# A change to a kernel

A Trainium2 kernel in raw Bass. Each change is traced through the code before it is run; then its result is given, and at the end why.

## The inputs

From the reference program:

~~~python
D_MODEL = 1024
BATCH = 1
SEQ = 512
DEPTH = 2
GRID_W = 64
CTX_LEN = 256
NORM_EPS = 1e-6
ROPE_BASE = 10000.0
N_MOD = 6
MLA_HEADS = 8
MLA_Q_LORA = 384
MLA_KV_LORA = 256
MLA_NOPE = 64
MLA_ROPE = 32
MLA_V = 64
MLA_WIDTH = MLA_HEADS * MLA_V
MLA_SCALE = (MLA_NOPE + MLA_ROPE) ** -0.5
ATTN_Q_BLOCK = 128
POOL_WINDOWS = (2, 4, 8, 16)
POOL_GROUPS = 4
POOL_GROUP_DIM = 128
POOL_WIDTH = POOL_GROUPS * POOL_GROUP_DIM
SWA_Q_HEADS = 8
SWA_KV_HEADS = 2
SWA_HEAD_DIM = 64
SWA_WINDOW = 128
SWA_BLOCK = 128
SWA_WIDTH = SWA_Q_HEADS * SWA_HEAD_DIM
SWA_SCALE = SWA_HEAD_DIM ** -0.5
N_BRANCHES = 3
IN_SPLITS = (MLA_Q_LORA, MLA_KV_LORA, MLA_ROPE, POOL_WIDTH, SWA_Q_HEADS * SWA_HEAD_DIM, SWA_KV_HEADS * SWA_HEAD_DIM, SWA_KV_HEADS * SWA_HEAD_DIM, N_BRANCHES * D_MODEL)
IN_OFFSETS = tuple(sum(IN_SPLITS[:j]) for j in range(len(IN_SPLITS) + 1))
IN_WIDTH = IN_OFFSETS[-1]
N_EXPERTS = 64
TOP_K = 8
N_GROUPS = 8
TOPK_GROUPS = 4
D_EXPERT = 256
D_SHARED = 256
~~~

The reference program's inputs, by name, type and shape:

~~~text
x: float32 [1, 512, 1024]
c: float32 [1, 1024]
ctx: float32 [1, 256, 1024]
c_ctx: float32 [1024]
w_mod: float32 [2, 1024, 6144]
b_mod: float32 [2, 6144]
g_mix: float32 [2, 1024]
g_ffn: float32 [2, 1024]
w_in: float32 [2, 1024, 5024]
g_mla_q: float32 [2, 384]
g_mla_kv: float32 [2, 256]
w_mla_uq: float32 [2, 384, 768]
w_mla_ukv: float32 [2, 256, 1024]
w_pool: float32 [2, 4, 128, 128]
pool_scale: float32 [2, 512]
swa_sink: float32 [2, 8]
w_br_mla: float32 [2, 512, 1024]
w_br_pool: float32 [2, 512, 1024]
w_br_swa: float32 [2, 512, 1024]
w_out: float32 [2, 1024, 1024]
w_router: float32 [2, 1024, 64]
router_bias: float32 [2, 64]
w_exp_gate: float32 [2, 64, 1024, 256]
w_exp_up: float32 [2, 64, 1024, 256]
w_exp_down: float32 [2, 64, 256, 1024]
w_sh_gate: float32 [2, 1024, 256]
w_sh_up: float32 [2, 1024, 256]
w_sh_down: float32 [2, 256, 1024]
g_final: float32 [1024]
~~~

## The kernel

This version passes the check below. Parts that the changes do not touch are left out, as marked.

~~~python
from contextlib import ExitStack
import concourse.bass as bass
from concourse import mybir
F32, F32R, BF16, I32 = mybir.dt.float32, mybir.dt.float32r, mybir.dt.bfloat16, mybir.dt.int32
ALU, ACT, AX = mybir.AluOpType, mybir.ActivationFunctionType, mybir.AxisListType
P = 128
D, DEPTH, SEQ, CTX = 1024, 2, 512, 256
DK = D // P
TOK = CTX + SEQ
NT, CT = TOK // P, CTX // P
EPS = 1e-6
QL, KVL, ROPE, POOLW, SWQ, SWKV = 384, 256, 32, 512, 512, 128
OFF_CQ, OFF_CKV, OFF_U, OFF_QS, OFF_KS, OFF_G = 0, 384, 672, 1184, 1696, 1952
HEADS, NOPE, VD, HD = 8, 64, 64, 64
# ... lines 15 to 30 left out
NVEC = 73
# ... lines 32 to 40 left out
def active(l):
    return list(range(NT)) if l < DEPTH - 1 else list(range(CT, NT))
# ... lines 43 to 46 left out
class Job:
    def __init__(self, kind, args, drain, slot, fill, count):
        self.kind, self.args, self.drain, self.slot, self.fill, self.count = kind, args, drain, slot, fill, count
def make_plan():
    jobs, names, panels = [], {}, []
    counts = {"act": 0, "dve": 0}
    def add(kind, *args, drain=None, panel=None):
        if drain is None:
            jobs.append(Job(kind, args, None, None, None, None))
            return
        counts[drain] += 1
        n = counts["act"] + counts["dve"]
        job = Job(kind, args, drain, (n - 1) % 3, n, counts[drain])
        jobs.append(job)
        names[(kind,) + args] = job
        for p in (panel if isinstance(panel, list) else [panel] if panel else []):
            if not panels or all(q[0] != p for q in panels):
                panels.append([p, job])
            for q in panels:
                if q[0] == p:
                    q[1] = job
    def modulation(l, p, *between):
        add("modr", l, p, drain="act", panel=("mod", l, p))
        for kind, args, kw in between:
# ... lines 71 to 79 left out
    def attention(l, br):
        items = [(t, h) for t in active(l) for h in range(HEADS)]
        late = []
        stacked = [("stack", l)] if br == "s" else None
        add("S", l, br, 0, drain="act" if br == "m" else "dve", panel=stacked)
        for i in range(len(items) + 2):
            if l == 0 and i in {"m": (3, 8, 13, 17), "s": (16,)}[br]:
                more_modulation()
            if i + 1 < len(items):
                add("S", l, br, i + 1, drain="act" if br == "m" else "dve", panel=stacked)
# ... lines 90 to 99 stand in the diff
    add("cvec", drain="act")
    for l in range(DEPTH):
        add("vec", l, drain="dve")
    for p in range(4):
        modulation(0, p)
    for l in range(DEPTH):
        A = active(l)
# ... lines 107 to 127 left out
        add("ks", l, drain="act", panel=("ks", l))
        add("vs", l, drain="act", panel=("ks", l))
# ... lines 130 to 178 left out
def build(nc, x, c, ctx, c_ctx, w_mod, b_mod, g_mix, g_ffn, w_in, g_mla_q, g_mla_kv, w_mla_uq, w_mla_ukv, w_pool,
# ... lines 180 to 188 left out
    with ExitStack() as stack:
        def sb(name, n, dt=F32, rows=P):
            return stack.enter_context(nc.sbuf_tensor(name, [rows, n], dt))
        def sem(name):
            return stack.enter_context(nc.semaphore(name))
# ... lines 194 to 199 left out
        HT = region("region_h", 6144)
        Q = region("region_q", 6144)
        K = region("region_k", 6336)
        VY = region("region_v", 6144)
        C = region("region_c", 4608)
# ... lines 205 to 210 left out
        ident = cst("ident")
# ... lines 212 to 216 left out
        AB = sb("AB", DEPTH * 32)
# ... lines 218 to 220 left out
        key = sb("key", 3 * E)
        over = sb("over", E * (MAXB - 1))
        best = sb("best", 8)
        place = sb("place", NT * 8, I32)
        choices = sb("choices", NT * 8, I32)
        rt = sb("rt", 6 * E)
        rsm = sb("rsm", 64)
        Mb = sb("Mb", NT * E, BF16)
        onesb, trib = sb("onesb", P, BF16), sb("trib", P, BF16)
        nbb, Gb = sb("nbb", 2, BF16), sb("Gb", TABN, BF16)
        endc = sb("endc", 16)
        tab = sb("tab", 2 * TABN + 8, I32, 1)
        idx_in, idx_out = sb("idx_in", 4, I32), sb("idx_out", 2, I32)
# ... lines 234 to 240 stand in the diff
            ("region_x", 6144), ("region_q", 6144), ("region_h", 6144), ("region_v", 6144), ("region_c", 4608),
            ("ring", RING * SLOT)))
        h_hi = XA_r.rearrange("p (k n) -> p k n", k=DK)
        h_lo = HT_r.rearrange("p (k n) -> p k n", k=DK)
        y_hi, y_lo = ({b: v.rearrange("p (c n) -> p c n", c=4) for b, v in parts.items()} for parts in (
# ... lines 246 to 250 left out
        XT = XA[:].rearrange("p (t d) -> p t d", t=NT)
# ... lines 252 to 257 left out
        def modrow(l, p):
            return VY[:, 4096:4608] if (l, p) < (0, 7) else C[:, 4096:4608]
# ... lines 260 to 264 left out
        QT = Q[:].rearrange("p (h n) -> p h n", h=HEADS)
        KT = K[:, 0:6144].rearrange("p (h n) -> p h n", h=HEADS)
        V = VY[:, 0:3072].rearrange("p (t n) -> p t n", t=NT)
        Ym = VY[:, 3072:6144].rearrange("p (c n) -> p c n", c=4)
        cs_m = VY[:, 3072:4096].rearrange("p (a n) -> p a n", a=2)
        cs_s = VY[:, 0:1024].rearrange("p (a n) -> p a n", a=2)
        Ys = VY[:, 0:3072].rearrange("p (c n) -> p c n", c=4)
# ... lines 272 to 279 stand in the diff
        VS = K[:, 5568:6336].rearrange("p (t n) -> p t n", t=NT)
        U = K[:, 0:4 * UW].rearrange("p (c n) -> p c n", c=4)
        UT = K[:, 4 * UW:6 * UW].rearrange("p (c n) -> p c n", c=2)
        MG = K[:, 0:6144].rearrange("p (k n) -> p k n", k=DK)
        SG = C[:, 0:1536].rearrange("p (a n) -> p a n", a=2)
        mtmp = C[:, 1536:3072].rearrange("p (a n) -> p a n", a=2)
# ... lines 286 to 288 left out
        fb = C[:, 0:2048].rearrange("p (a n) -> p a n", a=2)
        junk = C[:, 2048:3072]
        otmp = C[:, 3072:4096]
# ... lines 292 to 304 left out
        PS = stack.enter_context(nc.psum_tensor("ps", [P, 4096], F32))
        slot = [PS[:, 1024 * i:1024 * i + 1024] for i in range(3)]
        OB = [PS[:, 3072:3584], PS[:, 3584:4096]]
# ... lines 308 to 310 left out
        s_con, s_vec, s_mask = sem("s_con"), sem("s_vec"), sem("s_mask")
        s_vecs = [sem(f"s_vecs{l}") for l in range(DEPTH)]
        s_panel = [sem(f"s_panel{i}") for i in range(RING)]
        filled = sem("filled")
        drained = {"act": sem("drained_act"), "dve": sem("drained_dve")}
        s_x, s_xs, s_xr = sem("s_x"), sem("s_xs"), sem("s_xr")
        s_csm, s_css = sem("s_csm"), sem("s_css")
        ssq_ready, var_ready, rstd_ready, xn_ready = sem("ssq_ready"), sem("var_ready"), sem("rstd_ready"), sem("xn_ready")
# ... lines 319 to 325 stand in the diff
        piece_high, piece_low = sem("piece_high"), sem("piece_low")
        q_stacked, k_stacked = [sem("q_high"), sem("q_low")], [sem("k_high"), sem("k_low")]
        u_zero, pooled = sem("u_zero"), sem("pooled")
        x_new, f_ready, s_h = sem("x_new"), sem("f_ready"), [sem("s_h0"), sem("s_h1")]
        w_ready, s_w = sem("w_ready"), [sem("s_w0"), sem("s_w1")]
        sh_silu, sh_ready, s_sh = sem("sh_silu"), sem("sh_ready"), [sem("s_sh0"), sem("s_sh1")]
        setup_dve, s_zero, tab_ready = sem("setup_dve"), sem("s_zero"), sem("tab_ready")
        s_turns = sem("s_turns")
        cT_zero = sem("cT_zero")
        s_row, s_hz, s_acc1, sink_neg = sem("s_row"), sem("s_hz"), sem("s_acc1"), sem("sink_neg")
        s_comb, combined, s_out = [sem(f"s_comb{i}") for i in range(NT)], sem("combined"), sem("s_out")
        s_gfin, fin_ready = sem("s_gfin"), sem("fin_ready")
        loops_done, layer_done = sem("loops_done"), sem("layer_done")
        L = [{n: sem(f"{n}_{l}") for n in ("wgu0", "wgu1", "wgu2", "wgu3", "wdn0", "wdn1", "wdn2", "wdn3",
# ... lines 340 to 343 left out
        s_choice, s_empty, placed = sem("s_choice"), sem("s_empty"), sem("placed")
        chain = {e: [sem(f"chain_{e}"), 0] for e in ("act", "dve", "pool")}
        def step(e, eng, ins):
            chain[e][1] += 1
            ins.then_inc(chain[e][0], 1)
            eng.wait_ge(chain[e][0], chain[e][1])
        def after(eng, *name):
            j = names[name]
            eng.wait_ge(drained[j.drain], j.count)
        def full(l, kind):
            return l < DEPTH - 1 or kind in ("ckv", "kr", "ks")
        def pview(ps, everything, rows=P):
# ... lines 356 to 367 left out
        def key_tiles(l, br, i):
            return [k // P + j for _, k, n in attn(l, br, i)[3] for j in range(n // P)]
        def exp_no(l, i):
            return (HEADS * NT if l else 0) + i + 1
        def tile_no(l, br, t):
            return (2 * NT if l else 0) + (len(active(l)) if br == "s" else 0) + active(l).index(t)
# ... lines 374 to 433 left out
        def _(sp):
# ... lines 435 to 487 left out
            def load_panel(n):
                key, _ = panels[n]
                if n >= RING:
                    sp.wait_ge(filled, panels[n - RING][1].fill)
                for at, ks, src in panel_parts(key):
                    w = src.shape[2]
                    dst = ring[:, SLOT * (n % RING) + at:SLOT * (n % RING) + at + ks * w]
                    sp.dma_start(dst.rearrange("p (k n) -> p k n", k=ks), src).then_inc(s_panel[n % RING], 16)
# ... lines 496 to 507 left out
            for l in range(DEPTH):
# ... lines 509 to 512 left out
                sp.wait_ge(filled, names["yT", l, "m", NT - 1].fill)
                sp.dma_start(cs_s, rope_swa).then_inc(s_css, 16)
                load_until(("wo", l, 1))
                sp.wait_ge(filled, names["b", l, 3, 2, 1].fill)
# ... lines 517 to 526 left out
                sp.wait_ge(filled, names["o", l, A[-1]].fill)
# ... lines 528 to 549 left out
                sp.wait_ge(filled, names["sd", l, A[-1]].fill)
# ... lines 551 to 580 left out
        def _(pe):
            mm = nc.tensor.matmul
# ... lines 583 to 602 left out
            def weights2(l, what, col, n):
                i0, per = {"ks": (0, 2), "qs": (4, 1), "u": (12, 1)}[what]
                pe.wait_ge(piece_low, PIECES * l + {"ks": 4, "qs": 12, "u": 20}[what])
                out_ = []
                for k in range(DK):
                    _, at, high = split_piece(l, i0 + k // per)
                    c = 256 * (k % 2) * (per - 1) + col
                    out_.append((high[:, c:c + n], ring_r[:, at + c:at + c + n]))
                return out_
            def turn(ps, tiles):
# ... lines 613 to 619 stand in the diff
                n_blocks = pe.value_load(tab[0:1, 2 * TABN:2 * TABN + 1], min_val=1, max_val=max_blocks(l))
                def turn_tokens(s, gathered):
                    pe.wait_ge(sl[f"gat{s}"], gathered)
                    v = xg[s][:, 0:D].rearrange("s (p k) -> s k p", k=DK)
                    turn(m_tr, [(k * P, v[:, k, :]) for k in range(DK)]).then_inc(sl["tr_done"], 1)
                def gate_up(w, turns, n):
# ... lines 626 to 629 left out
                    for k in range(DK):
                        last = mm(m_gu[s], xgT[:, s, k, :], wgu[w][:, :, k, :], start=k == 0, stop=k == DK - 1)
                    last.then_inc(sl["gu_done"], 1)
                def turn_hidden(s, n):
                    pe.wait_ge(sl["h_ready"], n + 1)
                    hv = hb[:, s, :].rearrange("s (p c) -> s c p", c=2)
                    turn(m_h, [(cc * P, hv[:, cc, :]) for cc in range(2)]).then_inc(sl["hT_done"], 1)
# ... lines 637 to 662 left out
            for job in jobs:
                kind, a = job.kind, job.args
                if job.drain:
                    ps = slot[job.slot]
                    if len(fills) >= 3:
                        pe.wait_ge(drained[fills[-3].drain], fills[-3].count)
# ... lines 669 to 737 left out
                elif kind == "S":
# ... lines 739 to 753 left out
                    for at, key, n in parts:
                        if br == "m":
                            last = mm(ps[:, at:at + n], QT[0:96, h, t * P:t * P + P], KT[0:96, h, key:key + n], start=True, stop=True)
                            continue
                        for low in range(2):
                            last = mm(ps[:, at:at + n], QQ[:, h, t * P:t * P + P], keys2(l)[:, low, h // 4, key:key + n],
                                      start=low == 0, stop=low == 1)
                elif kind == "T":
                    l, br, i = a
                    if br == "m":
                        after(pe, "S", l, br, i)
                    else:
                        pe.wait_ge(exp_ready, exp_no(l, i))
                    n = len(key_tiles(l, br, i))
                    last = turn(ps, [(j * P, Pb[:, i % 2, j * P:j * P + P]) for j in range(n)])
# ... lines 769 to 791 stand in the diff
                    src = QS[a[1] % 2] if kind == "qsp" else KS
                    last = mm(ps[:, 0:SEQ], cst("perm16"), src[:, CTX:TOK], start=True, stop=True)
                elif kind == "vs":
                    w = weights2(a[0], "ks", SWKV, SWKV)
                    for t in range(NT):
# ... lines 797 to 810 left out
                elif kind in ("g", "b"):
                    l, n2, b, cc = a
                    buf = panel(("merge", l, n2, b))
                    if kind == "g":
# ... lines 815 to 818 left out
                        for k0, piece in gate_weights(i):
                            for k in range(piece.shape[1] // 256):
                                lo = at + 256 * (k0 + k)
                                w.append((piece[:, 256 * k + cc * P:256 * k + cc * P + P], ring_r[:, lo:lo + P]))
                        for col, tok, n in [(0, 0, TOK // 2), (512, TOK // 2, TOK // 2)] if full(l, kind) else [(0, CTX, SEQ)]:
                            last = project3(ps[:, col:col + n], w, rows2(tok, n))
                    elif b == 0:
                        w = chunks(buf[:, 2048:3072], 4, 256)
                        if n2 == cc == 0:
                            after(pe, "yT", l, "m", NT - 1)
                        last = project(ps, [w[:, k, cc * P:cc * P + P] for k in range(4)], [Ym[:, k, :] for k in range(4)],
                                       full(l, kind))
                    else:
                        pe.wait_ge(y_low, 8 * l + 4 * b)
                        pe.wait_ge(w_low, GATE_PANELS * l + gate_panel(l, n2, b) + 1)
                        at = SLOT * (panel_no["merge", l, n2, b] % RING) + cc * P
                        w = [(ring_r[:, at + 3072 + 256 * k:at + 3072 + 256 * k + P],
                              ring_r[:, at + 2048 + 256 * k:at + 2048 + 256 * k + P]) for k in range(4)]
# ... lines 837 to 839 left out
                elif kind == "bc":
                    l, which, s = a
                    pe.wait_ge(setup_dve, 2 * l + 2)
                    for k in range(DK):
                        last = mm(ps[:, k * P:k * P + P], column(l, which, s, k).broadcast_to([P, P]), ident,
# ... lines 845 to 902 left out
                elif kind == "moe":
                    for before in fills[-3:]:
                        pe.wait_ge(drained[before.drain], before.count)
                    moe(a[0])
                    loop_end(pe)
                if job.drain:
                    last.then_inc(filled, 1)
        @block.scalar
        def _(act):
            A_ = nc.scalar.activation
            def copy(o, i):
                return A_(o, i, ACT.Copy)
            def copy_scaled(o, i, factor):
                return A_(o, i, ACT.Copy, scale=factor)
            def moe(l):
# ... lines 918 to 920 left out
                def tokens(s, count):
                    act.wait_ge(sl["tr_done"], count)
                    copy(xgT[:, s, 0:4, :], m_tr[:, 0:512].rearrange("p (k s) -> p k s", k=4)).then_inc(sl["xgT_a"], 1)
                def silu(s, count):
                    act.wait_ge(sl["gu_done"], count)
# ... lines 926 to 930 left out
                with act.Fori(0, max_turns(l) // UNROLL) as m:
                    with act.If(UNROLL * m < n_blocks):
                        for r in range(UNROLL):
                            n, s = UNROLL * m + r + 1, (r + 1) % 2
                            with act.If(n < n_blocks):
                                silu(s, n + 1)
                            with act.If(n + 1 < n_blocks):
                                tokens(1 - s, n + 2)
                            with act.If(n <= n_blocks):
# ... lines 940 to 945 stand in the diff
                    act.wait_ge(filled, names["yT", l, "s", NT - 1].fill)
                for k0, piece in gate_weights(i):
                    ins = copy(piece, ring[:, at + 256 * k0:at + 256 * k0 + piece.shape[1]])
                if gate_key(l, i)[3]:
                    ins = copy(ring_r[:, at + 3072:at + 4096], ring[:, at + 2048:at + 3072])
                ins.then_inc(w_high, 1)
            for job in jobs:
                kind, a, ps = job.kind, job.args, slot[job.slot] if job.drain else None
# ... lines 954 to 959 stand in the diff
                        ins = A_(HT[:, t * D:t * D + D], XT[:, t, :], ACT.Square, accum_out=ssq[:, t:t + 1])
                    ins.then_inc(ssq_ready, 1)
                    act.wait_ge(var_ready, norm_no(l, 0))
                    A_(rstd[:, 0:NT], ssq[:, 0:NT], ACT.Sqrt).then_inc(rstd_ready, 1)
                if kind == "pm" and a[1] == 0:
                    weights_high(l, 0)
                if mine:
                    act.wait_ge(filled, job.fill)
# ... lines 968 to 970 left out
                elif kind == "modr":
                    last = copy(modrow(*a), ps[:, 0:512])
# ... lines 973 to 994 left out
                elif kind == "krp":
                    act.wait_ge(roped, roped_no(l, "k"))
                    for h in range(HEADS):
                        ins = copy(KT[64:96, h, :], kr)
                    ins.then_inc(rope_copied, 1)
# ... lines 1000 to 1002 left out
                elif kind == "qrp":
                    j = a[1]
                    act.wait_ge(roped, roped_no(l, j))
                    for h in range(4 * j, 4 * j + 4):
                        ins = copy(sview(QT[64:96, h, :], full(l, kind)),
                                   sview(qr[32 * (h % 4):32 * (h % 4) + 32, j, :], full(l, kind)))
                    ins.then_inc(rope_copied, 1)
# ... lines 1010 to 1016 left out
                elif kind == "S":
# ... lines 1018 to 1020 left out
                    g = tile_no(l, br, t)
                    if br == "m":
                        act.wait_ge(max_ready, max_no(l, i))
                    else:
                        after(act, "S", l, br, i)
                    if br == "m":
                        last = A_(Pb[:, i % 2, 0:w], ps[:, 0:w], ACT.Exp, scale=-1.0, bias=nb[:, 8 * (g % 2) + h:8 * (g % 2) + h + 1],
                                  accum_out=den[:, 8 * (g % 2) + h:8 * (g % 2) + h + 1])
                    else:
                        A_(Pb[:, i % 2, 0:w], Pb[:, i % 2, 0:w], ACT.Exp, scale=-1.0, bias=nb[:, 8 * (g % 2) + h:8 * (g % 2) + h + 1],
                           accum_out=den[:, 8 * (g % 2) + h:8 * (g % 2) + h + 1]).then_inc(exp_ready, 1)
                        if h == HEADS - 1:
# ... lines 1033 to 1044 stand in the diff
                    last = A_(sview(QS[a[1] % 2], full(l, kind)), pview(ps, full(l, kind)), ACT.Copy, scale=-SWA_SCALE)
                elif kind == "ks":
                    last = copy(sview(KS, True), pview(ps, True))
                elif kind == "qsp":
                    act.wait_ge(roped, 8 * l + 5 + a[1])
                    for h in (2 * a[1], 2 * a[1] + 1):
                        r, _ = halves(h)
                        copy(sview(QQ[r:r + 64, h, :], full(l, "qs")), sview(QS[a[1] % 2][r:r + 64, :], full(l, "qs")))\
                            .then_inc(q_stacked[0], 1)
                    if a[1] == 3:
                        act.wait_ge(filled, panels[panel_no["stack", l] - RING][1].fill)
                        for kv in range(2):
                            for r in (64 * kv, 64 - 64 * kv):
                                copy(keys2(l)[r:r + 64, 0, kv, :], KS[64 * kv:64 * kv + 64, :]).then_inc(k_stacked[0], 1)
                elif kind == "vs":
                    last = copy(VS, ps[:, 0:TOK].rearrange("p (t n) -> p t n", t=NT))
                elif kind == "u":
                    if a[1] == 0:
                        act.wait_ge(u_zero, l + 1)
                    last = copy(U[:, a[1], UL:UL + SEQ], ps[:, 0:SEQ])
                    if l < DEPTH - 1:
                        last = copy(U[:, a[1], UC:UC + CTX], ps[:, 512:512 + CTX])
                elif kind == "g":
                    i = gate_no(*a[1:])
                    if i >= 2:
                        after(act, "b", l, *gate_args(i - 2))
                    ev = full(l, kind)
                    A_(sview(SG[:, i % 2, :], ev), pview(ps, ev), ACT.Sigmoid).then_inc(drained["act"], 1)
                    if a[1] == a[3] == 0 and a[2]:
                        t0 = 0 if full(l, kind) else CTX
                        for k in range(4):
                            copy(y_hi[a[2]][:, k, t0:TOK], (Ym, Yp, Ys)[a[2]][:, k, t0:TOK]).then_inc(y_high, 1)
                    i = gate_panel(*a[:3])
                    if a[3] == 0 and i + 1 < GATE_PANELS:
                        weights_high(l, i + 1)
                elif kind == "bc":
                    if a[1] == "gt2":
                        after(act, "o", l, active(l)[-1])
                    last = copy(BC[a[1], a[2]], ps)
                elif kind == "o":
                    n = active(l).index(a[1])
                    after(act, "o", l, a[1])
# ... lines 1087 to 1093 left out
                elif kind == "sg":
                    n = active(l).index(a[1])
                    act.wait_ge(filled, job.fill)
# ... lines 1097 to 1128 left out
                if last is not None:
                    last.then_inc(drained["act"], 1)
                if kind == "S" and a[1] == "m" and a[2] in HALF:
                    k = HALF.index(a[2])
                    copy(h_hi[:, k, :], hT[:, k, :]).then_inc(h_high, 1)
                for i in split_now(kind, a) if kind != "qsp" else ():
                    key, at, high = split_piece(l, i)
                    loaded(act, key)
                    if i == 4:
                        act.wait_ge(filled, panels[panel_no["qs_high", l] - RING][1].fill)
                    elif i == 12:
                        act.wait_ge(filled, names["yT", l, "m", NT - 1].fill)
                    copy(high, ring[:, at:at + 512]).then_inc(piece_high, 1)
        @block.vector
        def _(dve):
            vec = nc.vector
            tt, ts, stt = vec.tensor_tensor, vec.tensor_scalar, vec.scalar_tensor_tensor
            def link(ins):
                step("dve", dve, ins)
            def rotate(rows, ps, tables, br, n_rows=P):
                lat, tmp = rows[:, CTX:TOK], tmp_rope[br][0:n_rows, 0:SEQ]
                tt(tmp, ps[0:n_rows, 0:SEQ], tables[0:n_rows, 1, :], ALU.mult)
                ins = tt(lat, lat, tables[0:n_rows, 0, :], ALU.mult)
                link(ins)
                return tt(lat, lat, tmp, ALU.add)
            def weights_low(l, i):
                at = SLOT * (panel_no[gate_key(l, i)] % RING)
                dve.wait_ge(w_high, GATE_PANELS * l + i + 1)
                for k0, piece in gate_weights(i):
                    a, b = at + 256 * k0, at + 256 * k0 + piece.shape[1]
                    ins = tt(ring_r[:, a:b], ring[:, a:b], piece, ALU.subtract)
                if gate_key(l, i)[3]:
                    a, b, c = at + 2048, at + 3072, at + 4096
                    ins = tt(ring_r[:, a:b], ring[:, a:b], ring_r[:, b:c], ALU.subtract)
                ins.then_inc(w_low, 1)
# ... lines 1164 to 1166 left out
            def route(l, t):
# ... lines 1168 to 1175 left out
                for g in range(GROUPS):
                    ins = vec.max(g8[:, g, :], sel[:, 8 * g:8 * g + 8])
# ... lines 1178 to 1201 left out
                ts(Wt[:, n % 2, :], t3, inv, ROUTED, ALU.mult, ALU.mult).then_inc(w_ready, 1)
            def place_tokens(l, t, ps):
# ... lines 1204 to 1210 left out
                vec.tensor_reduce(b, past, AX.X, ALU.add).then_inc(drained["dve"], 1)
                dve.wait_ge(drained["dve"], names["pos", l, t].count)
# ... lines 1213 to 1216 left out
            def moe(l):
                sl = L[l]
                n_blocks = dve.value_load(tab[0:1, 2 * TABN:2 * TABN + 1], min_val=1, max_val=max_blocks(l))
                def tokens(s, count):
                    dve.wait_ge(sl["tr_done"], count)
                    vec.tensor_copy(xgT[:, s, 4:8, :], m_tr[:, 512:1024].rearrange("p (k s) -> p k s", k=4))\
                        .then_inc(sl["xgT_b"], 1)
                def hidden(s, w, n):
                    e = dve.value_load(tab[0:1, bass.ds(n, 1)], min_val=0, max_val=E - 1)
                    dve.wait_ge(sl["silu_done"], n + 1)
                    stt(hb[:, s, :], s1[:, s, :], xg[w][:, bass.ds(e + D, 1)], m_gu[s][:, DE:2 * DE],
                        ALU.mult, ALU.mult).then_inc(sl["h_ready"], 1)
                def turned_hidden(s, n):
                    dve.wait_ge(sl["hT_done"], n + 1)
                    vec.tensor_copy(hTb[:, s, :], m_h).then_inc(sl["hT_ev"], 1)
# ... lines 1232 to 1238 left out
                with dve.Fori(0, max_turns(l) // UNROLL) as m:
                    with dve.If(UNROLL * m < n_blocks):
                        for r in range(UNROLL):
# ... lines 1242 to 1246 left out
                            with dve.If(n <= n_blocks):
                                dve.wait_ge(sl["dn_done"], n)
                                dve.wait_ge(sl[f"scat{1 - s}"], 16 * (UNROLL // 2 * m + r // 2 + 1))
                                vec.tensor_copy(yb[:, 1 - s, 512:1024], m_y[:, 512:1024]).then_inc(sl["y_b"], 1)
                            with dve.If(n < n_blocks):
                                turned_hidden(s, n)
            def combine(l):
# ... lines 1254 to 1266 left out
                for i, t in enumerate(A):
# ... lines 1268 to 1270 left out
                    tt(XT[:, t, :], XT[:, t, :], a[:, 0, :], ALU.add).then_inc(combined, 1)
# ... lines 1272 to 1274 left out
            vec.memset(cT[:], 0.0).then_inc(cT_zero, 1)
# ... lines 1276 to 1278 left out
            vec.memset(zero[:], 0.0).then_inc(s_zero, 1)
            for job in jobs:
                kind, a, ps = job.kind, job.args, slot[job.slot] if job.drain else None
                mine = job.drain == "dve"
                l = a[0] if a else 0
                last = None
                if kind == "mod" and a == (0, 0):
# ... lines 1286 to 1288 left out
                    for t in range(NT):
                        ts(XN[:, t, :], XT[:, t, :], rstd[:, t:t + 1], None, ALU.mult).then_inc(xn_ready, 1)
# ... lines 1291 to 1298 left out
                if mine:
                    dve.wait_ge(filled, job.fill)
# ... lines 1301 to 1306 left out
                elif kind == "mod":
# ... lines 1308 to 1313 left out
                    if a[1] in (3, 11):
                        last.then_inc(drained["dve"], 1)
                        last = None
                        dve.wait_ge(drained["dve"], job.count)
                        i, g, m = (0, V_GM, 1) if a[1] == 3 else (1, V_GF, 4)
                        gain = vecT[:, l * NVEC + g:l * NVEC + g + DK].unsqueeze(2).broadcast_to([P, DK, 2])
                        ins = stt(AB[:, l * 32 + 16 * i:l * 32 + 16 * i + 16].rearrange("p (k s) -> p k s", s=2),
                                  modT[:, l * 96 + 16 * m:l * 96 + 16 * m + 16].rearrange("p (k s) -> p k s", s=2),
                                  1.0, gain, ALU.add, ALU.mult)
                        ins.then_inc(setup_dve, 1)
# ... lines 1324 to 1330 left out
                elif kind in ("rq", "rk"):
# ... lines 1332 to 1334 left out
                    ts(v, pview(ps, ev), 1.0 / (KVL if i else QL), EPS, ALU.mult, ALU.add).then_inc(drained["dve"], 1)
                    dve.wait_ge(drained["dve"], job.count)
                    vec.reciprocal(v, v).then_inc(rms_rec, 1)
                    dve.wait_ge(rms_sqrt, 2 * l + 2 - i)
                    n, buf, g0 = (2, ckvT, V_GKV) if i else (3, cqT, V_GQ)
                    for k in range(n):
                        y = sview(buf[:, k, :], ev)
                        ins = stt(y, y, vecT[:, l * NVEC + g0 + k:l * NVEC + g0 + k + 1], v, ALU.mult, ALU.mult)
                    ins.then_inc(cn_ready, 1)
# ... lines 1344 to 1350 left out
                elif kind in ("qsp", "ksp"):
# ... lines 1352 to 1355 left out
                    if kind == "qsp":
                        dve.sem_inc(drained["dve"], 1)
# ... lines 1358 to 1376 left out
                elif kind == "S":
# ... lines 1378 to 1381 left out
                    dve.wait_ge(filled, job.fill)
                    b1 = nb[:, 8 * (g % 2) + h:8 * (g % 2) + h + 1]
                    if br == "m":
                        vec.tensor_reduce(b1, ps[:, 0:w], AX.X, ALU.min).then_inc(max_ready, 1)
                    else:
# ... lines 1387 to 1392 left out
                        ns = sink[:, (2 * l + 1) * HEADS + h:(2 * l + 1) * HEADS + h + 1]
                        vec.tensor_tensor_reduce(Pb[:, i % 2, 0:w], ps[:, at:at + w], band, 1.0, ns, ALU.add, ALU.min,
                                                 b1).then_inc(drained["dve"], 1)
                        if h == HEADS - 1:
                            dve.wait_ge(drained["dve"], job.count)
                            tt(nb[:, 16 + 8 * (g % 2):24 + 8 * (g % 2)], nb[:, 8 * (g % 2):8 * (g % 2) + 8],
# ... lines 1399 to 1406 stand in the diff
                    dve.wait_ge(o_full, g + 1)
                    d8, r8 = den[:, 8 * (g % 2):8 * (g % 2) + 8], rden[:, 8 * (g % 2):8 * (g % 2) + 8]
                    if br == "s":
# ... lines 1410 to 1417 stand in the diff
                    last = ts(Yp[:, g, CTX:TOK], ps[:, 0:SEQ], sc, None, ALU.mult)
                    if l < DEPTH - 1:
                        last = ts(Yp[:, g, 0:CTX], ps[:, 512:512 + CTX], sc, None, ALU.mult)
                elif kind == "b":
                    _, n2, b, cc = a
                    i = gate_no(n2, b, cc)
                    after(dve, "g", *a)
                    ev = full(l, kind)
                    gate, mrow = sview(SG[:, i % 2, :], ev), sview(MG[:, 2 * n2 + cc, :], ev)
                    if b == 0:
                        last = tt(mrow, gate, pview(ps, ev), ALU.mult)
# ... lines 1429 to 1433 left out
                    if cc == 0 and i + 1 < GATE_PANELS:
                        last.then_inc(drained["dve"], 1)
                        last = None
                        weights_low(l, i + 1)
                elif kind == "o":
# ... lines 1439 to 1448 left out
                    tt(XT[:, t, :], XT[:, t, :], otmp, ALU.add).then_inc(drained["dve"], 1)
# ... lines 1450 to 1457 left out
                    tt(fr, fr, BC["B2", s], ALU.add).then_inc(f_ready, 1)
# ... lines 1459 to 1478 left out
                elif kind == "tab":
# ... lines 1480 to 1485 left out
                    last.then_inc(drained["dve"], 1)
                    last = None
                    dve.wait_ge(drained["dve"], job.count)
# ... lines 1489 to 1493 left out
                if last is not None:
                    last.then_inc(drained["dve"], 1)
                elif kind in ("krp", "qrp", "ksp"):
                    dve.sem_inc(drained["dve"], 1)
                if kind == "T" and a[1] == "m" and a[2] in HALF:
                    k = HALF.index(a[2])
                    dve.wait_ge(h_high, DK * l + k + 1)
                    tt(h_lo[:, k, :], hT[:, k, :], h_hi[:, k, :], ALU.subtract).then_inc(h_low, 1)
                for i in split_now("S" if kind == "T" else kind, a) if kind in ("T", "qsp") else ():
                    _, at, high = split_piece(l, i)
                    dve.wait_ge(piece_high, PIECES * l + i + 1)
                    tt(ring_r[:, at:at + 512], ring[:, at:at + 512], high, ALU.subtract).then_inc(piece_low, 1)
        @block.gpsimd
        def _(pool):
# ... lines 1508 to 1511 left out
            for l in range(DEPTH):
                pool.dma_start(bias[:, l * E:l * E + E], router_bias[l].partition_broadcast(P)).then_inc(s_row, 16)
                pool.dma_start(sink[:, 2 * l * HEADS:(2 * l + 1) * HEADS], swa_sink[l].partition_broadcast(P)).then_inc(s_row, 16)
            pool.wait_ge(s_con, 16)
            pool.wait_ge(s_row, 32 * DEPTH)
            for l in range(DEPTH):
                ins = gp.tensor_scalar(sink[:, (2 * l + 1) * HEADS:(2 * l + 2) * HEADS],
                                       sink[:, 2 * l * HEADS:(2 * l + 1) * HEADS], -1.0, None, ALU.mult)
            ins.then_inc(sink_neg, 1)
# ... lines 1521 to 1526 left out
            for l in range(DEPTH):
                A, sl = active(l), L[l]
                pool.wait_ge(filled, names["yT", l, "m", NT - 1].fill)
# ... lines 1530 to 1532 left out
                for g in range(4):
# ... lines 1534 to 1545 left out
                    for start, n in ((UL, SEQ), (UC, CTX))[:2 if l < DEPTH - 1 else 1]:
                        for side in range(2):
                            v = w[:, start + side * (n - 8):start + side * (n - 8) + 8]
                            ins = gp.tensor_tensor(v, v, edge[:, side, :], ALU.mult)
                        link(ins)
                    for start, n in ((UL, SEQ), (UC, CTX))[:2 if l < DEPTH - 1 else 1]:
                        ins = gp.tensor_tensor(u[:, start:start + n], w[:, start:start + n], u[:, start:start + n], ALU.subtract)
                    ins.then_inc(pooled, 1)
# ... lines 1554 to 1597 left out
                pool.wait_ge(filled, names["sd", l, A[-1]].fill)
# ... lines 1599 to 1668 left out
def kernel(**inputs):
# ... lines 1670 to 1674 left out
    for name, a in [(n, inputs[n]) for n in _INS] + list(constants().items()):
        a = np.ascontiguousarray(a)
        arrays[f"in_{name}"] = a
        args.append(nc.dram_tensor(f"in_{name}", a.shape, mybir.dt.from_np(a.dtype), kind="ExternalInput").ap())
    args.append(nc.dram_tensor("out_0", (1, SEQ, D), F32, kind="ExternalOutput").ap())
# ... lines 1680 to 1682 left out
~~~

## The check

Each version is built for the chip and then run in the instruction-level simulator with its race detector on. The run must end, and the outputs must be finite and agree with the reference within bounds. A version can fail by a data race, a semaphore race, a deadlock, NaN or inf, wrong values, a read of memory that it has not written, or a refusal by the build. The simulator fills memory that was never written with NaN and refuses most reads of bytes that still belong to an earlier tile.

## Change 1, to the kernel above

~~~diff
--- before.py
+++ after.py
@@ -90,10 +90,10 @@
             if i < len(items):
                 add("T", l, br, i, drain="act" if i % 2 else "dve")
             for t in late:
-                add("yT", l, br, t, drain="act")
+                add("yT", l, br, t, drain="dve")
             late = []
-            if 1 <= i <= len(items):
-                add("PV", l, br, i - 1)
+            if i >= 2 and i % 2 == 0:
+                add("PV", l, br, i - 2)
                 if items[i - 1][1] == HEADS - 1:
                     late.append(items[i - 1][0])
     alt = ["act", "dve"]
@@ -234,7 +234,7 @@
         bias = sb("bias", DEPTH * E)
         sink = sb("sink", 2 * DEPTH * HEADS)
         mx, nb = sb("mx", 4), sb("nb", 32)
-        den, rden = sb("den", 16), sb("rden", 16)
+        den, rden, rden_wide2 = sb("den", 16), sb("rden", 16), sb("rden_wide", 256)
         def split_view(name, n):
             return nc.alloc_sbuf_tensor_at(f"{name}_split", [P, n], F32R, offset=start[name])[:]
         XA_r, Q_r, HT_r, VY_r, C_r, ring_r = (split_view(*v) for v in (
@@ -272,8 +272,8 @@
         Yp = Q[:, 0:3072].rearrange("p (c n) -> p c n", c=4)
         Y = {"m": Ym, "s": Ys}
         Pb = C[:, 0:1536].rearrange("p (a n) -> p a n", a=2)
-        PTb = C[:, 1536:3072].rearrange("p (a n) -> p a n", a=2)
-        ytok = C[:, 3072:4096].rearrange("p (a n) -> p a n", a=2)
+        PTb = C[:, 1536:3840].rearrange("p (a n) -> p a n", a=3)
+        rden_wide = [C[:, 3840:4096], rden_wide2[:]]
         QS = [C[:, 2560 + 768 * i:3328 + 768 * i] for i in range(2)]
         QQ = Q_r.rearrange("p (h n) -> p h n", h=HEADS)
         KS = K[:, 4800:5568]
@@ -319,7 +319,7 @@
         pre_ssq, pre_var, pre_rstd, summed = sem("pre_ssq"), sem("pre_var"), sem("pre_rstd"), sem("summed")
         rms_rec, rms_sqrt, cn_ready = sem("rms_rec"), sem("rms_sqrt"), sem("cn_ready")
         roped, rope_copied = sem("roped"), sem("rope_copied")
-        max_ready, exp_ready, o_full, o_drained = sem("max_ready"), sem("exp_ready"), sem("o_full"), sem("o_drained")
+        max_ready, exp_ready, o_full, rden_ready = sem("max_ready"), sem("exp_ready"), sem("o_full"), sem("rden_ready")
         sink_sum, sink_exp = sem("sink_sum"), sem("sink_exp")
         h_high, h_low, w_high, w_low = sem("h_high"), sem("h_low"), sem("w_high"), sem("w_low")
         y_high, y_low = sem("y_high"), sem("y_low")
@@ -613,7 +613,7 @@
                 for at, t in tiles:
                     last = nc.tensor.transpose(ps[0:t.shape[1], at:at + t.shape[0]], t, ident[0:t.shape[0], 0:t.shape[0]])
                 return last
-            tiles_done = [0]
+            tiles_done = []
             def moe(l):
                 sl = L[l]
                 pe.wait_ge(tab_ready, l + 1)
@@ -769,23 +769,26 @@
                 elif kind == "PV":
                     l, br, i = a
                     t, h = attn(l, br, i)[:2]
-                    g = tiles_done[0]
+                    g = len(tiles_done)
                     after(pe, "T", l, br, i)
+                    after(pe, "T", l, br, i + 1)
                     if h == 0 and g >= 2:
-                        pe.wait_ge(o_drained, g - 1)
+                        after(pe, "yT", *tiles_done[g - 2])
                     ks = key_tiles(l, br, i)
                     for j, kt in enumerate(ks):
-                        v = V[:, kt, VD * h:VD * h + VD] if br == "m" else VS[:, kt, HD * (h // 4):HD * (h // 4) + HD]
-                        last = mm(OB[g % 2][:, VD * h:VD * h + VD], PTb[:, i % 2, j * P:j * P + P], v,
-                                  start=j == 0, stop=j == len(ks) - 1)
-                    if h == HEADS - 1:
+                        for hh in range(2):
+                            v = V[:, kt, VD * (h + hh):VD * (h + hh) + VD] if br == "m" else VS[:, kt, HD * (h // 4):HD * (h // 4) + HD]
+                            last = mm(OB[g % 2][VD * hh:VD * hh + VD, VD * h:VD * h + P], v, PTb[:, (i + hh) % 3, j * P:j * P + P],
+                                      start=j == 0, stop=j == len(ks) - 1)
+                    if h == HEADS - 2:
                         last.then_inc(o_full, 1)
-                        tiles_done[0] += 1
+                        tiles_done.append((l, br, t))
                 elif kind == "yT":
                     l, br, t = a
                     g = tile_no(l, br, t)
-                    pe.wait_ge(o_drained, g + 1)
-                    last = turn(ps, [(j * P, ytok[:, g % 2, j * P:j * P + P]) for j in range(4)])
+                    pe.wait_ge(rden_ready, g + 1)
+                    for j in range(4):
+                        last = nc.tensor.transpose(ps[:, j * P:j * P + P], rden_wide[j // 2][:, j % 2 * P:j % 2 * P + P], ident)
                 elif kind in ("qsp", "ksp"):
                     l = a[0]
                     after(pe, kind[:2], *a)
@@ -940,6 +943,11 @@
                                 act.wait_ge(sl["dn_done"], n)
                                 act.wait_ge(sl[f"scat{1 - s}"], 16 * (UNROLL // 2 * m + r // 2 + 1))
                                 copy(yb[:, 1 - s, 0:512], m_y[:, 0:512]).then_inc(sl["y_a"], 1)
+            def turned(l, br, i):
+                job = names["T", l, br, i]
+                n = P * len(key_tiles(l, br, i))
+                act.wait_ge(filled, job.fill)
+                copy(PTb[:, i % 3, 0:n], slot[job.slot][:, 0:n]).then_inc(drained["act"], 1)
             def weights_high(l, i):
                 at = loaded(act, gate_key(l, i))
                 if i == 0:
@@ -954,6 +962,10 @@
                 mine = job.drain == "act"
                 l = a[0] if a else 0
                 last = None
+                if kind == "T":
+                    continue
+                if kind == "S" and a[2] and names["T", l, a[1], a[2] - 1].drain == "act":
+                    turned(l, a[1], a[2] - 1)
                 if kind == "modr" and a == (0, 0):
                     for t in range(NT):
                         act.wait_ge(s_x, 32)
@@ -1033,12 +1045,8 @@
                             act.wait_ge(sink_sum, sink_no(l, t))
                             A_(nb[:, 16 + 8 * (g % 2):24 + 8 * (g % 2)], nb[:, 16 + 8 * (g % 2):24 + 8 * (g % 2)], ACT.Exp)\
                                 .then_inc(sink_exp, 1)
-                elif kind == "T" and mine:
-                    n = P * len(key_tiles(l, a[1], a[2]))
-                    last = copy(PTb[:, a[2] % 2, 0:n], ps[:, 0:n])
-                elif kind == "yT":
-                    t = a[2]
-                    last = copy(Y[a[1]][:, :, t * P:t * P + P], ps[:, 0:512].rearrange("p (c n) -> p c n", c=4))
+                elif kind == "PV" and a[2] + 2 == HEADS * len(active(l)):
+                    turned(l, a[1], a[2] + 1)
                 elif kind == "qs":
                     if a[1] >= 2:
                         act.wait_ge(q_stacked[1], 8 * l + 2 * a[1] - 2)
@@ -1399,8 +1407,8 @@
                                sink[:, 2 * l * HEADS:(2 * l + 1) * HEADS], ALU.add).then_inc(sink_sum, 1)
                 elif kind == "T" and mine:
                     n = P * len(key_tiles(l, a[1], a[2]))
-                    last = vec.tensor_copy(PTb[:, a[2] % 2, 0:n], ps[:, 0:n])
-                elif kind == "PV" and a[2] % HEADS == HEADS - 1:
+                    last = vec.tensor_copy(PTb[:, a[2] % 3, 0:n], ps[:, 0:n])
+                elif kind == "PV" and a[2] % HEADS == HEADS - 2:
                     _, br, i = a
                     t = attn(l, br, i)[0]
                     g = tile_no(l, br, t)
@@ -1410,8 +1418,14 @@
                         dve.wait_ge(sink_exp, sink_no(l, t))
                         link(tt(d8, d8, nb[:, 16 + 8 * (g % 2):24 + 8 * (g % 2)], ALU.add))
                     link(vec.reciprocal(r8, d8))
-                    tt(ytok[:, g % 2, :].rearrange("p (h n) -> p h n", h=HEADS), OB[g % 2].rearrange("p (h n) -> p h n", h=HEADS),
-                       r8.unsqueeze(2).broadcast_to([P, HEADS, VD]), ALU.mult).then_inc(o_drained, 1)
+                    for i in range(2):
+                        ins = vec.tensor_copy(rden_wide[i].rearrange("p (h n) -> p h n", h=4),
+                                              r8[:, 4 * i:4 * i + 4].unsqueeze(2).broadcast_to([P, 4, VD]))
+                    ins.then_inc(rden_ready, 1)
+                elif kind == "yT":
+                    t = a[2]
+                    last = tt(Y[a[1]][:, :, t * P:t * P + P], OB[tile_no(*a) % 2].rearrange("p (c n) -> p c n", c=4),
+                              ps[:, 0:512].rearrange("p (c n) -> p c n", c=4), ALU.mult)
                 elif kind == "pm":
                     g = a[1]
                     sc = vecT[:, l * NVEC + V_PS + g:l * NVEC + V_PS + g + 1]
~~~

### Trace

1. The hunks in order.
 - Plan: `yT` is drained by "dve" instead of "act". `PV` is added only at even `i >= 2`, for items `i - 2` and `i - 1`.
 - `rden_wide2`: a new SBUF tile of 256 columns (1 KiB per partition).
 - `PTb`: two buffers of 768 become three, C[1536:3840]. `ytok` goes. `rden_wide` is C[3840:4096] plus the new tile.
 - Semaphore `o_drained` becomes `rden_ready`.
 - `tiles_done` becomes a list of yT names.
 - PE `PV`: two heads per job, v stationary, output on partitions 64*hh of `OB[g % 2]`. PE `yT`: transposes of `rden_wide`.
 - ACT: `turned` copies an act-drained T; it is called ahead of the next `S` job or at the last `PV`. The T and yT branches go.
 - DVE: T uses `% 3`; `PV` writes `rden_wide`; `yT` multiplies `OB` by `ps` into Y.

2. Plan arithmetic. Layer 0 has 6 tiles × 8 heads = 48 items. PV(0) is added at i=2, PV(22) at i=24, PV(46) at i=48. `items[i - 1][1] == HEADS - 1` is tested at i=8: item 7, head 7, so `late` gets tile 0 and yT is added at i=9. The last is i=48, with yT at i=49, and `range(len(items) + 2)` ends at 49. Layer 1 has 32 items: PV(30) at i=32, yT at i=33. Every item is covered once.

3. PSUM shape of PV. For h=0, hh=0 writes partitions 0:64, columns 0:128; hh=1 writes partitions 64:128, the same columns. For h=6 the columns are 384:512. The stationary v has 64 columns, so each output covers two whole quadrants, starting at 0 or 64. Are two open `start` groups in one bank harmful? By the Trainium skill's PSUM page, the cleared bits are those of the bank on the quadrants written, and these two groups have disjoint quadrants. The previous pair's groups are complete when the next pair starts. This closes.

4. PTb reuse. T(i) writes buffer i % 3. Do T(3) and PV(0) conflict on buffer 0? ACT copies T(3) after `filled` reaches T(3)'s fill; the plan puts PV(0) before T(3) on PE, and the skill's TensorE page says matmuls complete in program order. For T(4) on buffer 1, PV(0) is earlier again. PV(2) uses buffers 2 and 0 and precedes T(5), T(6). Closes.

5. QS in C[2560:4096] overlaps PTb and `rden_wide[0]`. `qs` on ACT waits for its own fill. If that job follows the m branch's last yT (the plan lines are left out), all PE readers are done by then.

6. OB reuse. `after(pe, "yT", *tiles_done[g - 2])` waits for the DVE multiply that reads OB, the last reader. `rden_ready` goes up once per tile, after the second copy; DVE completes its queue in FIFO order. Does tile g+1's `rden_wide` write meet tile g's transposes? The m-branch PV of head 6 on tile 1 follows yT(0) on PE, and DVE waits `o_full` for it. Closes.

7. The order of ACT's increments. The plan numbers act jobs as they are added. The attention loop adds `S` i+1 first, then `T` i. For br "m", layer 0, start: S0, S1, T0(dve), S2, T1(act), S3, T2(dve), PV0, S4, T3(act). Relative to a base act count c, the recorded counts are S0=c+1, S1=c+2, S2=c+3, T1=c+4, S3=c+5, S4=c+6, T3=c+7.

8. What ACT executes. At job S2 the test `kind == "S" and a[2] and names["T", l, a[1], a[2] - 1].drain == "act"` looks at T1, which is act-drained, so `turned(l, "m", 1)` runs before S2's exp. It waits for T1's fill, copies, and does `.then_inc(drained["act"], 1)`. Then S2's exp runs and its `last` increments. At T1's own place `kind == "T"` continues. Actual values: S0 c+1, S1 c+2, T1 copy c+3, S2 exp c+4. The two are swapped against the recorded counts.

9. Is it a deadlock? T1 on PE needs S1 (c+2), and the slot user three fills back is S1 also. Both are met before S2's exp, so ACT gets its fill. No hang here.

10. Does the swap let PE run early? T2 on PE executes `after(pe, "S", l, br, i)` with S2's recorded count c+3. That is reached by the T1 copy, while S2's exp has not yet run. Other waits before T2: its `fills[-3]` among S2, T1, S3 is S2, again c+3. S3's `fills[-3]` is T0, on dve. PV0, which waits for T1 at c+4, comes after T2 in the plan. Nothing printed makes PE wait for c+4 before T2.

11. Bytes involved. T2 transposes `Pb[:, 0, ...]`, which S2's exp writes (`i % 2` = 0). With fill numbers n+1 for S0, S2 is the fourth and T2 the seventh, so both have the same slot: PE writes the PSUM slot that ACT's exp still reads as `ps[:, 0:w]`. Two unordered pairs, one in SBUF and one in a PSUM bank. The same recurs for T4 against S4: T3's copy brings c+6, S4's recorded count. The last trip, T46 against S46, is the same. The T of odd items is not hit: S3's count c+5 is met by its own exp. In branch "s", the exp uses `exp_ready` and S is drained by dve, so no swap occurs there.

12. DVE `yT`: `tt(Y..., OB[...], ps...)` has both tensor inputs in PSUM. The Trainium skill states that VectorE given two reads the second as zeros and reports no error. That would make Ym and Ys wrong, but only from tile 0's yT, well after T2. Whether the build refuses this operand pair, the skill does not say; it describes a silent misread.

13. Ys read by ACT in "g" after DVE's write: with b=2, gate number at least 2 makes ACT wait for a `b` job on dve; the merge plan lines are left out, so this is not taken further. The 1 KiB of new SBUF is small and the total cannot be formed.

14. Ranking. The early release of T2 by the T1 copy's increment is present on every run, as no other wait orders T2 behind S2's exp, and it is met at the third item of the first attention. The two-PSUM multiply comes later and would give wrong values or a refusal. The forecast is a data race between PE's transposes for T2 and ACT's exp for S2, on Pb and on the shared PSUM slot.

Verdict before the run: it fails with a data race (chance of passing: 3 in 100).

### Result

The version was refused by the build.

~~~text
AssertionError: tensor_tensor: in0 and in1 cannot both be in PSUM; an instruction reads at most one non-scalar input from PSUM (copy one to SBUF first)
  line 1694, in kernel: build(nc, *args)
  line 1150, in build: @block.vector
  line 1427, in _: last = tt(Y[a[1]][:, :, t * P:t * P + P], OB[tile_no(*a) % 2].rearrange("p (c n) -> p c n", c=4),
~~~

## Trying a fix

Step 12 found it: line 1427's `in0`, `OB`, and `in1`, `ps`, are both PSUM. One operand must pass through SBUF; the dead Y slice holds it. Steps 7 to 11 hold too, so the recorded counts of `S` i+1 and odd `T` i must follow ACT's order.

~~~diff
--- before.py
+++ after.py
@@ -90,4 +90,7 @@
             if i < len(items):
                 add("T", l, br, i, drain="act" if i % 2 else "dve")
+                if br == "m" and i % 2 and i + 1 < len(items):
+                    scores, weights = names["S", l, br, i + 1], names["T", l, br, i]
+                    scores.count, weights.count = weights.count, scores.count
             for t in late:
                 add("yT", l, br, t, drain="dve")
@@ -1425,6 +1428,7 @@
                 elif kind == "yT":
                     t = a[2]
-                    last = tt(Y[a[1]][:, :, t * P:t * P + P], OB[tile_no(*a) % 2].rearrange("p (c n) -> p c n", c=4),
-                              ps[:, 0:512].rearrange("p (c n) -> p c n", c=4), ALU.mult)
+                    y = Y[a[1]][:, :, t * P:t * P + P]
+                    link(vec.tensor_copy(y, ps[:, 0:512].rearrange("p (c n) -> p c n", c=4)))
+                    last = tt(y, OB[tile_no(*a) % 2].rearrange("p (c n) -> p c n", c=4), y, ALU.mult)
                 elif kind == "pm":
                     g = a[1]
~~~

The multiply now has one PSUM input, and `link` orders its read of Y behind the copy. Swapping the two counts makes T2 wait for c+4, S2's exp, while S4's slot wait takes T1's copy at c+3. No ACT increment lies between the pair, so no cycle appears. No space is added. The remaining risk is an overlap of PTb's third buffer or a Y consumer in left-out lines that the refusal hid. Chance of passing: 80 in 100.

The patched version passed the check.

The run confirms that the version with both hunks builds and agrees with the reference; it was not run on a chip. The patch cures the fault: `OB` is the multiply's only PSUM input. It gives up the direct multiply, since DVE first copies into Y and waits for that copy through `link`. The count swap closes the pairing of steps 7 to 11 by the printed lines, but no run tested it alone, so it is not proven. The fix's words on `S4` hold only where `S4` directly follows `T2` among the drained jobs, as in layer 1. In layer 0 `more_modulation()` is called between them; its lines are left out, and if it adds a drained job there, the first such job takes the slot wait on `T1`, not `S4`.

## Why change 1 failed

A VectorE instruction may take at most one non-scalar input from PSUM. The Trainium skill's PSUM page gives this limit, and the builder enforces it while tracing the vector block, before anything is simulated.

The kernel before the change kept to it: its `tt` took `OB` with `r8.unsqueeze(2).broadcast_to(...)`, and `r8` lies in the SBUF tile `rden`. The old `yT` only copied `ps` into Y.

On a chip. The build refuses this version, so no program exists and nothing reaches a chip.

The trace in hindsight. Step 12 found the operand pair but left the refusal open, and step 14 ranked the multiply last because it "comes later". That ordering applies execution time to something decided while the kernel is built. The check names a refusal by the build among the ways to fail, so an operand pair beyond the PSUM page's limit made refusal the first thing to weigh.

The race of steps 7 to 11 follows from the printed lines for `S2` and `T1`, but the start of PE's `S` branch is left out and could hold a further wait, and no run showed the race. The patched version exchanges the two recorded counts, so that they follow the order of ACT's increments.

Step 7 also gives `S4=c+6` and `T3=c+7`, ignoring that `more_modulation()` is called at `i` = 3 in layer 0 before `S4` is added. Those two numbers, and the `c+6` in step 11, are not established. That `S4` and `T3` are swapped does not rest on them, since no act job stands between the two in the plan.

To carry over. When a change rewrites a VectorE instruction, trace each input to its memory: at most one non-scalar input may lie in PSUM. The build refuses a `tensor_tensor` with two, and a build refusal comes before any race that only a run can show.
